# A change to a kernel

A Trainium2 kernel in raw Bass. Each change is traced through the code before it is run; then its result is given, and at the end why.

## The inputs

From the reference program:

~~~python
D_MODEL = 1024
BATCH = 1
SEQ = 512
DEPTH = 1
GRID_W = 64
CTX_LEN = 256
N_HEADS = 16
Q_RANK = 256
KV_RANK = 128
NOPE_DIM = 64
ROPE_DIM = 32
V_DIM = 64
ROPE_THETA = 10000.0
Q_BLOCK = 128
ATTN_SCALE = (NOPE_DIM + ROPE_DIM) ** -0.5
CONV_CH = D_MODEL
CONV_WIDTH = 31
CONV_HALF = CONV_WIDTH // 2
P_HEADS = 8
N_KEYS = 128
N_EXPERTS = N_KEYS * N_KEYS
P_DK = 256
P_TOPK = 16
P_CHUNK = 128
EPS = 1e-6
OFF_Q = 0
OFF_KV = Q_RANK
OFF_CONV = Q_RANK + KV_RANK + ROPE_DIM
OFF_GATE = OFF_CONV + 2 * CONV_CH
N_IN = OFF_GATE + 2 * D_MODEL
DEPTH_2 = 2
N_MIXERS = 2
N_A = (DEPTH_2 + 1) // 2
N_B = DEPTH_2 // 2
A_HEADS = 16
A_QK_DIM = 64
A_V_DIM = 64
A_KV_RANK = 256
IDX_HEADS = 8
IDX_DIM = 64
TOPK_MAX = 256
A_SPLITS = [A_HEADS * A_QK_DIM,
            A_HEADS * A_QK_DIM + A_KV_RANK,
            A_HEADS * A_QK_DIM + A_KV_RANK + IDX_HEADS * IDX_DIM,
            A_HEADS * A_QK_DIM + A_KV_RANK + IDX_HEADS * IDX_DIM + IDX_DIM]
A_IN = A_SPLITS[-1] + IDX_HEADS
def setup_inputs(seed=0):
    out = dict(first_inputs(seed))
    for name, value in second_inputs(seed + 1).items():
        if name != "x":
            out[name + "_2"] = value
    return out
def setup_inputs(seed=0):
    import zlib
    import numpy as np
    out = dict(_drawn_inputs(seed))
    spreads = {}
    factors = {'ctx': 3.555,
     'norm1_g': 5.769,
     'q_norm_g': 8.0,
     'kv_norm_g': 8.0,
     'conv_b': 6.969,
     'conv_ln_g': 5.741,
     'conv_ln_b': 8.0,
     'ada_b_2': 3.517,
     'a_kv_norm_2': 8.0,
     'b_subln_2': 8.0}
    for name, (base, spread) in spreads.items():
        noise = np.random.default_rng([zlib.crc32(name.encode()), seed]).standard_normal(out[name].shape)
        drawn = base * np.exp(spread * noise) if base else spread * noise
        out[name] = __import__('jax').numpy.asarray(drawn.astype(out[name].dtype))
    for name, factor in factors.items():
        out[name] = (out[name] * factor).astype(out[name].dtype)
    return out
~~~

## The kernel

This version passes the check below. Parts that the changes do not touch are left out, as marked.

~~~python
from contextlib import ExitStack
import numpy as np
import concourse.bass as bass
from concourse import mybir
F32 = mybir.dt.float32
F32R = mybir.dt.float32r
U32 = mybir.dt.uint32
ACT = mybir.ActivationFunctionType
ALU = mybir.AluOpType
AX = mybir.AxisListType
P = 128
D = 1024
KC = D // P
T = 512
TC = 256
TB = T // P
KEYS = T + TC
HEADS = 16
PAIRS = HEADS // 2
NOPE, ROPE, VD = 64, 32, 64
QK = NOPE + ROPE
# ... lines 22 to 28 stand in the diff
GB = ND // 32
GI = ND // 64
NORM_TILES = 78
IDX_H = 8
SEL = 128
FF = 4096
EPS1, EPS2 = 1e-6, 1e-5
NEG = -1e30
LOWEST = -3.0e38
TAKEN = -1.0e38
SCALE1 = float(QK) ** -0.5
SCALE2 = 64.0 ** -0.5
IW_SCALE = float(IDX_H) ** -0.5 * 64.0 ** -0.5
ALPHA = 4.0 ** 0.25
LAM_INIT = 0.8 - 0.6 * float(np.exp(-0.3))
BUCKETS = 32
GRID_W = 64
RING = 4
AHEAD = 3
BLOCKS = 8 * PAIRS
EARLY_CONV = 5 * (CONV_W + 1)
R_IN = 0
R_CONV = 1
R_GATE = R_CONV + 4
R_MLA = R_GATE + 4
R_WO = R_MLA + 2
R_PW = R_WO + 2
R_OUT = R_PW + 2
R_PQ = R_OUT + 2
# ... lines 58 to 64 stand in the diff
R_MLP1 = R_AWO + 2
R_DIFF = R_MLP1 + 16
R_BWO = R_DIFF + 6
# ... lines 68 to 78 stand in the diff
MLA_MODS = 32
_cols = {}
_at = 0
for _name, _n in [("c", 8 * 4), ("b_mod", 48), ("ada_b", 96), ("norm1_g", 8), ("norm2_g", 8),
                  ("q_norm_g", 2), ("kv_norm_g", 1), ("conv_w", 8 * CONV_W), ("conv_b", 8),
                  ("conv_ln_g", 8), ("conv_ln_b", 8), ("final_g", 8), ("ln_g", 32), ("ln_b", 32),
                  ("a_kv_norm", 2), ("b_subln", 1)]:
    _cols[_name] = _at
    _at += _n
PACK = _at
BIAS_Z = 640
def build(nc, w_all, w_mods, w_modr, c_rows, x_t, ctx_t, pack, trig, trig_q, sub_keys, rel_bias, bias_hot, b_lambda, w_uv, out):
    gates_dram = nc.dram_tensor("gates_scratch", [16, P, T], F32).ap()
    peer_gate_dram = nc.dram_tensor("peer_gate_scratch", [GB, P, P * 32], F32).ap()
    act_dram = nc.dram_tensor("act_scratch", [CHUNK_ROUNDS, P, RING, ND], F32).ap()
    bias_row_dram = nc.dram_tensor("bias_row_scratch", [HEADS, P, BIAS_Z], F32)
    bias_rows = bias_row_dram.ap()
    with ExitStack() as ctx:
        def sem(name):
            return ctx.enter_context(nc.semaphore(name))
        base = (nc.sbuf_base + 127) // 128 * 128
        def at(kb, name, shape, dt=F32):
            return nc.alloc_sbuf_tensor_at(name, shape, dt, offset=base + int(kb * 1024))
        raw = [at(4 * j, f"raw{j}", [P, 8, P]) for j in range(RING)]
        w_hi = [at(16 + 4 * j, f"w_hi{j}", [P, 8, P], F32R) for j in range(RING)]
        w_lo = [at(32 + 4 * j, f"w_lo{j}", [P, 8, P], F32R) for j in range(RING)]
        mod_in = [at(48 + 4 * j, f"mod_in{j}", [P, D]) for j in range(2)]
        mod_up = [at(kb, f"mod_up{q}", [P, 2, MOD_UP * P]) for q, kb in enumerate((72, 88, 125.5 + 17, 125.5 + 63))]
        X = at(56, "X", [P, KC, T])
        RH = at(72, "RH", [P, KC, T], F32R)
        RL = at(88, "RL", [P, KC, T], F32R)
        sq = [at(104 + 2 * j, f"sq{j}", [P, T]) for j in range(2)]
        root = at(108, "root", [P, T])
        rinv = at(110, "rinv", [P, T])
        t_sb = [at(112 + 2 * j, f"t_sb{j}", [P, T]) for j in range(2)]
        f_sb = [at(116 + 2 * j, f"f_sb{j}", [P, T]) for j in range(2)]
        pk = at(120, "pk", [P, PACK])
        ident = at(122.5, "ident", [P, P])
        ones = at(123, "ones", [P, P])
        MOD = at(123.5, "MOD", [P, MOD_UP, 2])
# ... lines 119 to 123 left out
        psum_row = at(124.5, "psum_row", [P, 4])
# ... lines 125 to 128 left out
        S = 125.5
        ypad = at(S, "ypad", [P, KC, T + 2 * HALF_W])
        KT = [[at(S + kb + 3 * m, f"KT{x}_{m}", [P, KEYS]) for m in range(2)] for x, kb in enumerate((17, 70))]
# ... lines 132 to 136 left out
        CX = at(S + 39, "CX", [P, KC, TC])
        CH = at(S + 47, "CH", [P, KC, TC], F32R)
        CL = at(S + 55, "CL", [P, KC, TC], F32R)
        cqT = at(S + 63, "cqT", [P, 2, T])
        ckvT = at(S + 67, "ckvT", [P, KEYS])
        sig = [at(S + 70 + 2 * j, f"sig{j}", [P, T]) for j in range(2)]
        QT = [[at(kb + 2 * m, f"QT{x}_{m}", [P, T]) for m in range(2)] for x, kb in enumerate((S + 39, 107))]
        VT = at(S + 43, "VT", [P, KEYS])
        Vk = [at(kb, f"Vk{x}", [P, 6, P]) for x, kb in enumerate((S + 46, 104))]
        trig2 = at(S + 80, "trig2", [P, T])
        mrow = at(S + 47, "mrow", [P, T])
        cvec = at(118, "cvec", [P, 8, 32])
        rinvc = at(S + 79, "rinvc", [P, TC])
        Pm = [at(S + kb, f"Pm{j}", [P, KEYS]) for j, kb in enumerate((49, 52, 67))]
        PT = at(S + 55, "PT", [P, 6, T])
        Mg = at(S + 17, "Mg", [P, KC, T])
        gate_sb = at(S + 33, "gate_sb", [P, KC, T])
        VH = at(S + 49, "VH", [P, KC, T], F32R)
        VL = at(S + 65, "VL", [P, KC, T], F32R)
        SK = at(S, "SK", [P, 16, P])
        qs = [at(S + 8 + 2 * j, f"qs{j}", [P, T]) for j in range(2)]
        left = at(S + 12, "left", [P, TB, NK])
        cand = at(S + 14, "cand", [P, TB, 256])
        cand2 = at(S + 18, "cand2", [P, TB, 256])
        hit = at(S + 22, "hit", [P, TB, 256])
        top_v = [at(S + 26 + m / 4, f"top_v{m}", [P, TB, TOPK]) for m in range(2)]
        top_i = [at(S + 26.5 + m / 4, f"top_i{m}", [P, TB, TOPK], U32) for m in range(2)]
        top_f = [at(S + 27 + m / 4, f"top_f{m}", [P, TB, TOPK]) for m in range(2)]
        best = at(S + 27.5, "best", [P, TB, TOPK])
        best_i = at(S + 27.75, "best_i", [P, TB, TOPK], U32)
        half_i = [at(S + 28 + m / 4, f"half_i{m}", [P, TB, TOPK], U32) for m in range(2)]
        half_f = [at(S + 28.5 + m / 4, f"half_f{m}", [P, TB, TOPK]) for m in range(2)]
        zsum = at(S + 29, "zsum", [P, TB * PEER_H])
        zmax = at(S + 29.25, "zmax", [P, TB * PEER_H])
        E = [at(S + 76 + 2 * m, f"E{m}", [P, TB, PEER_H, TOPK]) for m in range(3)]
        crow = at(S + 76, "crow", [P, D])
        sc_sb = [at(S + 32 + 2 * g, f"sc_sb{g}", [P, TB, NK]) for g in range(16)]
        act_out = [at(104 + 2 * c, f"act_out{c}", [P, ND]) for c in range(RING)]
        Gs = [at(S + 16 * j, f"Gs{j}", [P, P, 32]) for j in range(2)]
# ... lines 176 to 193 stand in the diff
        KVH = at(S, "KVH", [P, 2, T], F32R)
        KVL = at(S + 4, "KVL", [P, 2, T], F32R)
        M = [None] + [at(S + 8 + 2 * b, f"M{b + 1}", [P, T], F32R) for b in range(3)]
        ident_r = at(104, "ident_r", [P, P], F32R)
        kvT = at(S + 14, "kvT", [P, 2, T])
        iqT = at(S + 18, "iqT", [P, 4, T])
        ikT = at(S + 26, "ikT", [P, T])
        iwT = at(S + 28, "iwT", [P, T])
        IW = at(S + 30, "IW", [P, TB, IDX_H])
        top8 = at(S + 30.25, "top8", [P, 4, 8])
        score = [None] + [at(S + 31 + 2 * b, f"score{b + 1}", [P, T]) for b in range(3)]
        hotz = at(S + 38, "hotz", [BUCKETS + 1, BIAS_Z])
        relb = at(S + 40.5, "relb", [BUCKETS + 1, HEADS])
        lb_sb = at(S + 34, "lb_sb", [P, 256])
        brow = at(S + 41, "brow", [HEADS, BIAS_Z])
        Tb = [at(S + 14 + 2 * j, f"Tb{j}", [P, T]) for j in range(4)]
        Qa = at(S + 46, "Qa", [P, PAIRS, T])
        Ka = at(S + 62, "Ka", [P, PAIRS, T])
        Va = [at(kb, f"Va{p}", [P, TB, P]) for p, kb in
              enumerate((S + 22, S + 24, S + 28, 106, 112, 114, 116, 118))]
        q2 = [at(kb, f"q2_{j}", [P, T]) for j, kb in enumerate((S + 22, 106))]
        k2 = [at(kb, f"k2_{j}", [P, T]) for j, kb in enumerate((S + 24, 114))]
        vT2 = at(S + 26, "vT2", [P, T])
        v2 = [at(kb, f"v2_{j}", [P, TB, P]) for j, kb in enumerate((S + 28, 118))]
        ss = [at(S + 30 + 2 * j, f"ss{j}", [P, T]) for j in range(2)]
        P2 = [at(S + kb, f"P2_{j}", [P, T]) for j, kb in enumerate((34, 36, 78, 80))]
        E2 = P2 + ss
        PT2 = [at(kb, f"PT2_{j}", [P, TB, T]) for j, kb in enumerate((S + 38, 48))]
        OH = at(S + 46, "OH", [P, KC, T], F32R)
        OL = at(S + 62, "OL", [P, KC, T], F32R)
        HH = at(S, "HH", [P, 16, T], F32R)
        HL = at(S + 32, "HL", [P, 16, T], F32R)
        Y2 = at(S + 64, "Y2", [P, KC, T])
        ps = ctx.enter_context(nc.psum_tensor("ps", [P, 8, T], F32))
        psf = ps[:].rearrange("p b t -> p (b t)")
        def bank(b, n=T):
            return psf[:, b * T:b * T + n]
        def col(name, k=0, n=1):
            c = _cols[name] + k
# ... lines 233 to 268 left out
        act_saved = [sem(f"act_saved{x}") for x in range(2)]
# ... lines 270 to 311 left out
        def product(slot, weight_tiles, out_ap, rhs_pairs, start=True, stop=True):
            last = None
            n = len(weight_tiles)
            for x, (k, (rh, rl)) in enumerate(zip(weight_tiles, rhs_pairs)):
# ... lines 316 to 365 left out
        def dve_total(dve, tl, total, w):
            for k in range(1, KC):
                dve.wait_ge(sq_done, tl["sq"] + k + 1)
                nc.vector.tensor_tensor(total[:, 0:w], sq[0][:, 0:w] if k == 1 else total[:, 0:w],
                                        sq[k % 2][:, 0:w], ALU.add).then_inc(sq_used, 1)
# ... lines 371 to 434 left out
        def dve_centre(dve, tl, src, b=5):
            tl["mean"] += 1
            dve.wait_ge(sums_done, tl["mean"])
            nc.vector.tensor_scalar(rinv[:], bank(b), 1.0 / D, None, ALU.mult)
# ... lines 439 to 461 left out
        def _(sp):
# ... lines 463 to 484 left out
            sp.dma_start(crow[:], bass.AP(c_rows.tensor, 0, [[0, P], [1, D]])).then_inc(crow_in, 16)
# ... lines 486 to 492 left out
            with sp.Fori(R_MLA + 4, R_UV) as r:
                for j in range(RING):
                    weights(r, j)
            for j in range(RING):
                weights(R_UV, j)
            for x in range(2):
                modulation(MLA_MODS + x, x)
            for u in range(3):
                weights(R_UV + 1, u)
            with sp.Fori(0, LATE) as i:
                for c in range(RING):
                    weights(i + (R_UV + 1 + (c + 3) // RING), (c + 3) % RING)
                    modulation(i * 4 + (MLA_MODS + 2 + c), c % 2)
            with sp.Fori(0, MOD_ROUNDS) as q:
                weights(q + (R_D + 1), 3)
                modulation(q * 2 + (MLA_MODS + 4 * LATE + 2), 0)
                weights(q + (R_D + 2), 0)
                weights(q + (R_D + 2), 1)
                modulation(q * 2 + (MLA_MODS + 4 * LATE + 3), 1)
                weights(q + (R_D + 2), 2)
            weights(R_D + MOD_ROUNDS + 1, 3)
            with sp.Fori(R_D + MOD_ROUNDS + 2, R_DSA_IN) as r:
                for j in range(RING):
                    weights(r, j)
            for u in range(3 * RING + 1):
                weights(R_DSA_IN + u // RING, u % RING)
                if u >= 7:
                    modulation(MODX_N - 13 + u, (u - 7) % 2)
            for j in range(1, RING):
                weights(R_DSA_IN + 3, j)
            with sp.Fori(R_DSA_IN + 4, ROUNDS + 1) as r:
                for j in range(RING):
                    weights(r, j)
            for k in range(KC):
                sp.wait_ge(norm_f, NORM_TILES - KC + k + 1)
                sp.dma_start(out[:, k, :], X[:, k, :]).then_inc(out_done, 16)
            sp.wait_ge(out_done, 16 * KC)
        @block.gpsimd
        def _(pool):
            g = nc.gpsimd
            g.memset(cvec[:], 0.0).then_inc(cvec_zero, 1)
            g.memset(ones[:], 1.0)
            g.memset(ident[:], 0.0)
            g.memset(eps[:, 0:1], EPS1)
            g.memset(eps[:, 1:2], EPS2)
            g.memset(ypad[:], 0.0)
            g.iota(iota[:], pattern=[[1, P]], base=0, channel_multiplier=0,
                   allow_small_or_imprecise_dtypes=True).then_inc(iota_made, 1)
            pool.drain()
            g.affine_select(out=ident[:], in_=ident[:], compare_op=ALU.not_equal, fill=1.0, base=0,
                            pattern=[[-1, P]], channel_multiplier=1).then_inc(consts_made, 1)
            with pool.Fori(0, GI) as i:
                for b in range(2):
                    pool.wait_ge(g_evac, 16 * i + 8 * b + 8)
                    pool.dma_start(peer_gate_dram[i * 2 + b],
                                   Gs[b][:].rearrange("p e t -> p (e t)")).then_inc(g_out[b], 16)
            for b in range(2):
                pool.wait_ge(g_out[b], 16 * GI)
            def gather(n):
                if n == 2:
                    for x in range(2):
                        pool.wait_ge(act_saved[x], 32 * CHUNK_ROUNDS)
                if n >= 3:
                    pool.wait_ge(acc_done, n - 2)
                g.indirect_dma_start(UV[n % 3][:], None, w_uv,
                                     bass.IndirectOffsetOnAxis(ap=pair_i[:, n:n + 1], axis=0)).then_inc(uv_in[n % 3], 16)
            gd = peer_gate_dram.rearrange("b p (r x) -> p b r x", x=P)
            for n in range(2):
                gather(n)
            for q in range(CHUNK_ROUNDS + 1):
                if q < CHUNK_ROUNDS:
                    if q >= 2:
                        pool.wait_ge(w_done, RING * (q - 1))
                    pool.dma_start(GL[q % 2][:], gd[:, :, q, :]).then_inc(gl_in[q % 2], 16)
                    for x in range(2):
                        pool.wait_ge(act_saved[x], 32 * (q + 1))
                    pool.dma_start(act_in[q % 2][:], act_dram[q]).then_inc(act_back[q % 2], 16)
                for n in range(max(PER * (q - 1) + 2, 2), min(PER * q + 2, NS)):
                    gather(n)
            for b in range(1, TB):
                pool.wait_ge(ix_scored, b)
                blk = score[b][:, b * P:(b + 1) * P]
                g.affine_select(out=blk, in_=blk, compare_op=ALU.is_ge, fill=LOWEST, base=0,
                                pattern=[[-1, P]], channel_multiplier=1).then_inc(ix_masked, 1)
            pool.wait_ge(bias_out, 16)
            for a in range(2):
                if a:
                    pool.wait_ge(unit_done, RING * R_DIFF)
                for p in range(PAIRS):
                    for m in range(2):
                        if p >= 2:
                            pool.wait_ge(att[a]["mx"], 8 * (p - 1))
                        src = bass.AP(bias_row_dram, (2 * p + m) * P * BIAS_Z + P - 1,
                                      [[BIAS_Z - 1, P], [1, T]])
                        pool.dma_start(Tb[2 * (p % 2) + m][:], src).then_inc(
                            bias_in[2 * (p % 2) + m], 16)
        def act_root_table(act):
            nc.scalar.activation(lam[:, 6:7], eps[:, 0:1], ACT.Sqrt)
        def act_residual_norm(act, tl, r0, layer, which):
            act_root_table(act)
            for n in range(8):
                hi_ahead(act, r0 + n // 4, n % 4)
            act_post(act, tl, layer, which)
        def act_post(act, tl, layer, which):
            act_squares(act, tl, xk, KC, T, act_centred(act, tl))
# ... lines 598 to 632 left out
        def act_selected(act):
            sc, A = nc.scalar, att[0]
            def exponential(u, m):
                w, x, c = (u % TB + 1) * P, 2 * u + m, (2 * u + m) % 4
                act.wait_ge(A["mx"], x + 1)
                sc.activation(E2[x % 6][:, 0:w], E2[x % 6][:, 0:w], ACT.Exp, bias=nmax[:, c:c + 1], scale=-1.0,
                              accum_out=psum_row[:, c:c + 1]).then_inc(A["ex"], 1)
# ... lines 640 to 662 left out
        def act_diff(act):
# ... lines 664 to 680 left out
            def exponentials(u):
                w, c = (u % TB + 1) * P, 2 * u % 4
                for m in range(2):
                    e = E2[(2 * u + m) % 6][:, 0:w]
                    act.wait_ge(A["mx"], 2 * u + m + 1)
                    sc.activation(e, e, ACT.Exp, bias=nmax[:, c + m:c + m + 1], scale=-1.0,
                                  accum_out=psum_row[:, c + m:c + m + 1]).then_inc(A["ex"], 1)
# ... lines 688 to 762 left out
        def _(act):
# ... lines 764 to 795 left out
            for n, (lo, w) in enumerate(((0, T), (T, TC))):
# ... lines 797 to 856 left out
            def exponential(t):
# ... lines 858 to 860 left out
                sc.activation(Pm[t % 3][:], bank(2 * (t % 2), KEYS), ACT.Exp, bias=nmax[:, t % 2:t % 2 + 1],
                              accum_out=psum_row[:, t % 2:t % 2 + 1]).then_inc(exp_done, 1)
# ... lines 863 to 945 left out
            def act_early(r, n, c, split=True):
# ... lines 947 to 949 left out
                act.wait_ge(act_saved[c % 2], 32 * n + 16 * (c // 2))
                sc.activation(act_out[c][:], bank(c, ND), ACT.Gelu).then_inc(up_free, 1)
                act.wait_ge(up_free, RING * n + c + 1 + RING)
                act.dma_start(act_dram[n, :, c, :], act_out[c][:]).then_inc(act_saved[c % 2], 16)
# ... lines 954 to 976 left out
            act.dma_start(crow2[:], bass.AP(c_rows.tensor, D, [[0, P], [1, D]])).then_inc(crow_in, 16)
# ... lines 978 to 995 left out
            with act.Fori(0, LATE - 1) as i:
                for c in range(RING):
                    act_early(i + R_UV, i + EARLY, c)
            def act_w(q, par, c):
                act.wait_ge(w_done, RING * q + c + 1)
                sc.activation(WH[par][:, c, :], wf[c % 2][:], ACT.Copy).then_inc(wh_done, 1)
            def pair_weight(n):
                act.wait_ge(dot_done, n + 1)
                sc.activation(pair_a[:, n % 4:n % 4 + 1], pair_s[:, n:n + 1], ACT.Gelu).then_inc(pair_ready, 1)
                act.wait_ge(pair_ready, 2 * n + 1)
                sc.activation(pair_w[:, n:n + 1], pair_a[:, n % 4:n % 4 + 1], ACT.Copy,
                              scale=pair_g[:, n:n + 1]).then_inc(pair_ready, 1)
            def act_down(q, par, more=True):
                for c in range(RING):
                    hi_ahead(act, q + R_D, c)
# ... lines 1011 to 1013 left out
                    if more and c in DOT_AT:
                        pair_weight(PER * (q + 1) + DOT_AT.index(c))
            for c in range(RING):
                act_early(R_D - 1, CHUNK_ROUNDS - 1, c)
                act_w(0, 0, c)
                if c in DOT_AT:
                    pair_weight(DOT_AT.index(c))
            for q in range(CHUNK_ROUNDS - 1):
                act_down(q, q % 2)
            act_root_table(act)
            act_down(CHUNK_ROUNDS - 1, 1, False)
            for n, k in enumerate(LAST_ORDER):
# ... lines 1026 to 1076 left out
        def dve_retrieve(dve, tl):
# ... lines 1078 to 1080 left out
            def pick(g, r, k0, k1, breaks):
# ... lines 1082 to 1109 left out
                for b in range(TB):
                    v.tensor_tensor(cand[:, b, :].rearrange("p (x y) -> p x y", x=TOPK),
                                    top_v[0][:, b, :].unsqueeze(2).to_broadcast([P, TOPK, TOPK]),
                                    top_v[1][:, b, :].unsqueeze(1).to_broadcast([P, TOPK, TOPK]), ALU.add)
# ... lines 1114 to 1139 left out
                for x in range(2):
                    for b in range(TB):
                        v.tensor_tensor(hit[:, b, :].rearrange("p (x y) -> p x y", x=TOPK),
                                        half_f[x][:, b, :].unsqueeze(2).to_broadcast([P, TOPK, TOPK]),
                                        io16, ALU.is_equal)
                    dve.drain()
                    splits(9 + 3 * x)
                    for b in range(TB):
                        hb = hit[:, b, :].rearrange("p (x y) -> p x y", x=TOPK)
                        v.tensor_tensor(hb, hb, top_f[x][:, b, :].unsqueeze(1).to_broadcast([P, TOPK, TOPK]),
                                        ALU.mult)
                    dve.drain()
                    splits(10 + 3 * x)
                    v.tensor_reduce(E[x][:, :, h, :], hit[:].rearrange("p b (x y) -> p b x y", x=TOPK),
                                    AX.X, ALU.add)
                    dve.drain()
                    splits(11 + 3 * x)
            for j in range(RING):
                lo_ahead(dve, R_PQ, j)
            for i in range(1, 4):
                for j, (k0, k1, breaks) in enumerate(((0, 1, 3), (1, 6, 15), (6, 7, 3), (7, 12, 15))):
                    pick(RING * i - RING + j, R_PQ + 3 * i - 2, k0, k1, breaks)
            for j, (k0, k1, breaks) in enumerate(((0, 1, 3), (1, 8, 15), (8, 9, 3), (9, 16, 15))):
                pick(12 + j, R_UP, k0, k1, breaks)
            bv = E[2][:].rearrange("p b h k -> p (b h) k")
            v.tensor_copy(zmax[:], bv[:, :, 0])
            dve.drain()
            v.tensor_tensor(bv, bv, zmax[:].unsqueeze(2).to_broadcast([P, TB * PEER_H, TOPK]), ALU.subtract)
            dve.drain().then_inc(z_ready, 1)
            dve.wait_ge(z_exp, 1)
            v.tensor_reduce(zsum[:], bv, AX.X, ALU.add)
            dve.drain()
            v.reciprocal(zsum[:], zsum[:])
            dve.drain()
            v.tensor_tensor(bv, bv, zsum[:].unsqueeze(2).to_broadcast([P, TB * PEER_H, TOPK]), ALU.mult)
            for c in range(2):
                lo_ahead(dve, R_UP + 4, c)
            dve.drain()
            for x in range(PARTS):
                tok, rows = slice(P - NS, P), slice(NS * x, NS * x + NS)
                hs = slice(PEER_H // PARTS * x, PEER_H // PARTS * (x + 1))
# ... lines 1181 to 1187 stand in the diff
        def dve_residual_norm(dve, tl, r0, layer, which):
            v = nc.vector
            g0 = 48 * layer + 16
            v.tensor_scalar(gain[:, :, 1], MOD2[:, g0:g0 + 8], 1.0, None, ALU.add)
            dve.drain()
            for n in range(8):
                lo_ahead(dve, r0 + n // 4, n % 4)
                dve.wait_ge(unit_done, RING * r0 + n + 1)
                v.scalar_tensor_tensor(X[:, n, :], bank(n % 4), gain[:, n, 1:2], X[:, n, :], ALU.mult,
                                       ALU.add).then_inc(x_made, 1)
            dve.drain()
            dve_post(dve, tl, layer, which)
        def dve_post(dve, tl, layer, which):
            v = nc.vector
            last = (layer, which) == (1, 1)
            c = (layer * 2 + which) * 8
            if not last:
                s0 = 48 * layer + 24 if which == 0 else 48
                g = gain[:, :, 0]
                v.tensor_scalar(g, MOD2[:, s0 + 8:s0 + 16], 1.0, None, ALU.add)
                dve.drain()
                v.tensor_tensor(shift[:], g, col("ln_b", c, 8), ALU.mult)
                dve.drain()
                v.tensor_tensor(g, g, col("ln_g", c, 8), ALU.mult)
                v.tensor_tensor(shift[:], shift[:], MOD2[:, s0:s0 + 8], ALU.add)
                dve.drain()
            dve_centre(dve, tl, xk, 5 if which == 0 else 0)
            dve_rinv(dve, tl, T)
            if last:
                dve_scaled(dve, tl, xk, KC, T)
            else:
                dve_scaled(dve, tl, xk, KC, T, rhk, rlk)
                for k in range(KC):
                    v.scalar_tensor_tensor(X[:, k, :], X[:, k, :], col("ln_g", c + k), rinv[:],
                                           ALU.mult, ALU.mult)
                dve.drain()
                for k in range(KC):
                    v.tensor_scalar(X[:, k, :], X[:, k, :], col("ln_b", c + k), ALPHA, ALU.add, ALU.mult)
        def bias_block(dve, a, p, m, b):
            if b == 0:
                dve.wait_ge(bias_in[2 * (p % 2) + m], 64 * a + 16 * (p // 2) + 16)
            return Tb[2 * (p % 2) + m][:, (TB - 1 - b) * P:TB * P]
        def dve_selected(dve):
            v, A = nc.vector, att[0]
            def biased(u, m):
# ... lines 1233 to 1238 left out
                v.tensor_tensor_reduce(E2[x % 6][:, 0:w], bank(x % 4, w), tb, -1.0, -LOWEST,
                                       ALU.add, ALU.min, nmax[:, c:c + 1]).then_inc(A["mx"], 1)
            def normalised(u):
                w, c = (u % TB + 1) * P, 2 * u % 4
                dve.wait_ge(A["ex"], 2 * u + 2)
                v.reciprocal(rrow[:, c:c + 2], psum_row[:, c:c + 2])
# ... lines 1245 to 1263 left out
        def dve_diff(dve):
            v, A = nc.vector, att[1]
            def biased(u):
# ... lines 1267 to 1270 left out
                for m in range(2):
                    tb = bias_block(dve, 1, p, m, b)
                    dve.wait_ge(A["s"], 2 * u + m + 1)
                    v.tensor_tensor_reduce(E2[(2 * u + m) % 6][:, 0:w], bank(m, w), tb, -1.0, -LOWEST,
                                           ALU.add, ALU.min, nmax[:, c + m:c + m + 1]).then_inc(A["mx"], 1)
            def normalised(u):
# ... lines 1277 to 1279 left out
                v.reciprocal(rrow[:, c:c + 2], psum_row[:, c:c + 2])
# ... lines 1281 to 1324 left out
        def dve_mlp(dve, tl, a, r0):
            v, L = nc.vector, mlp
            g0 = 48 * a + 40
            v.tensor_scalar(gain[:, :, 1], MOD2[:, g0:g0 + 8], 1.0, None, ALU.add)
            dve.drain()
            for i in range(2):
# ... lines 1331 to 1340 left out
                for n in range(16):
                    lo_ahead(dve, r0 + i * 8 + 4 + n // 4, n % 4)
                    if n % 2:
# ... lines 1344 to 1347 left out
                        else:
                            v.tensor_tensor(Y2[:, d, :], Y2[:, d, :], bank(4 + d % 4), ALU.add).then_inc(L["acc"], 1)
                            dve.drain()
                            v.scalar_tensor_tensor(X[:, d, :], Y2[:, d, :], gain[:, d, 1:2], X[:, d, :],
                                                   ALU.mult, ALU.add).then_inc(x_made, 1)
            dve.drain()
        @block.vector
        def _(dve):
# ... lines 1356 to 1368 left out
            for c in range(2):
                v.tensor_tensor(MOD[:, :, c].rearrange("p (n j) -> p n j", n=4),
                                bank(7).rearrange("p (j n x) -> p n j x", j=4, n=4)[:, :, :, c],
                                col("b_mod", 0, MOD_UP).rearrange("p (n j) -> p n j", n=4), ALU.add)
            dve.drain()
            for c in range(2):
                v.scalar_tensor_tensor(gain[:, :, c], MOD[:, 8:16, c], 1.0, col("norm1_g", 0, 8),
                                       ALU.add, ALU.mult)
# ... lines 1377 to 1399 left out
            for m in range(2):
                v.tensor_tensor(KT[0][m][NOPE:QK, 0:T], t_sb[0][NOPE:QK], t_sb[1][NOPE:QK], ALU.add)
                v.tensor_copy(KT[0][m][NOPE:QK, T:KEYS], ps[NOPE:QK, 6, 0:TC])
            dve.drain().then_inc(in_evac_d, 1)
            def taps(c, lo, hi):
                for t in range(lo, min(hi, CONV_W)):
# ... lines 1406 to 1408 left out
                    if t == 0:
                        dve.wait_ge(tap_done, 32 * c)
                        ins = v.tensor_scalar(acc[:], y, w, pk[:, bass.ds(c + _cols["conv_b"], 1)],
                                              ALU.mult, ALU.add)
                    elif t == 1:
                        ins = v.tensor_scalar(acc[:], y, w, None, ALU.mult)
                    else:
                        dve.wait_ge(tap_done, 32 * c + t - 1)
                        ins = v.scalar_tensor_tensor(acc[:], y, w, acc[:], ALU.mult, ALU.add)
                    ins.then_inc(tap_done, 1)
            def store_conv(c):
                dve.wait_ge(tap_done, 32 * c + CONV_W)
                v.tensor_tensor(ypad[:, c, 0:T], f_sb[0][:], f_sb[1][:], ALU.add).then_inc(tap_done, 1)
# ... lines 1422 to 1459 left out
            def rotated(p, b):
# ... lines 1461 to 1464 left out
                for m in range(2):
                    rows = slice(ROPE * m, ROPE * m + ROPE)
                    ins = v.tensor_tensor(QT[p % 2][m][NOPE:QK], t_sb[0][rows], t_sb[1][rows], ALU.add)
# ... lines 1468 to 1472 left out
            def normalised(t):
                dve.wait_ge(exp_done, t + 1)
                v.reciprocal(rrow[:, t % 2:t % 2 + 1], psum_row[:, t % 2:t % 2 + 1])
# ... lines 1476 to 1519 left out
            v.tensor_tensor(MODX[:, 0:MLA_MODS], MODX[:, 0:MLA_MODS], col("b_mod", MOD_UP, MLA_MODS), ALU.add)
# ... lines 1521 to 1541 left out
            for n in range(8):
# ... lines 1543 to 1550 left out
                v.tensor_tensor(Mg[:, n, :], Mg[:, n, :], f_sb[0][:], ALU.add).then_inc(pw_evac, 1)
# ... lines 1552 to 1554 left out
            v.scalar_tensor_tensor(gain[:, :, 0], MODX[:, 16:24], 1.0, col("norm2_g", 0, 8), ALU.add, ALU.mult)
            for n in range(8):
                lo_ahead(dve, R_OUT + n // 4, n % 4)
                dve.wait_ge(unit_done, RING * R_OUT + n + 1)
                v.scalar_tensor_tensor(X[:, n, :], bank(n % 4), MODX[:, n:n + 1], X[:, n, :],
                                       ALU.mult, ALU.add).then_inc(out_evac, 1)
# ... lines 1561 to 1580 left out
                lo_ahead(dve, R_G + GI, c)
            dve.wait_ge(e_tp, 5)
            for x in range(PARTS):
                v.tensor_copy(xrow[NS * x:NS * x + NS], psf[0:NS, 4 * T:4 * T + D])
            def weigh(q, par, c, loaded):
                if c == 0:
                    dve.wait_ge(gl_in[par], 16 * loaded)
                    dve.wait_ge(act_back[par], 16 * loaded)
                if not (isinstance(q, int) and RING * q + c < 2):
                    dve.wait_ge(wl_done, RING * q + c - 1)
                gl = GL[par][:, :, 32 * c:32 * c + 32]
                v.tensor_tensor(wf[c % 2][:].rearrange("p (b t) -> p b t", b=GB),
                                act_in[par][:, c, :].rearrange("p (b t) -> p b t", b=GB), gl,
                                ALU.mult).then_inc(w_done, 1)
            def weigh_low(q, par, c):
                dve.wait_ge(wh_done, RING * q + c + 1)
                v.tensor_tensor(WL[par][:, c, :], wf[c % 2][:], WH[par][:, c, :].bitcast(F32),
                                ALU.subtract).then_inc(wl_done, 1)
            def in_lo(r, c):
                lo_ahead(dve, r, c)
                n = MODX_N - 8 + RING * (r - R_DSA_IN) + c
                dve_mod(dve, n % 2, n // 2 + 1, MODX[:, n:n + 1], crow2)
            def up_lo(i, c):
                lo_ahead(dve, i + R_UV, c)
                dve_mod(dve, c % 2, i * 2 + (MLA_MODS // 2 + 1 + c // 2),
                        MODX[:, bass.ds(i * 4 + (MLA_MODS + c), 1)], crow2)
            def down_mod(q, y):
                n = MLA_MODS + 4 * LATE + 2 * q + y
                dve_mod(dve, y, n // 2 + 1, MODX[:, n:n + 1], crow2)
            def dot(n):
                dve.wait_ge(uv_in[n % 3], 16 * (n // 3) + 16)
                v.scalar_tensor_tensor(UV[n % 3][:, 0:D], UV[n % 3][:, 0:D], 1.0, xrow[:], ALU.mult, ALU.mult,
                                       accum_out=pair_s[:, n:n + 1]).then_inc(dot_done, 1)
            def gathered(n):
                dve.wait_ge(pair_ready, 2 * n + 2)
                w = pair_w[:, n:n + 1]
                if n:
                    dve.wait_ge(acc_done, n)
                    ins = v.scalar_tensor_tensor(Y[:], UV[n % 3][:, D:2 * D], w, Y[:], ALU.mult, ALU.add)
                else:
# ... lines 1621 to 1630 stand in the diff
                    if loaded is not None:
                        if c % 2 == 0:
                            weigh(q + 1, 1 - par, c, loaded)
                            weigh(q + 1, 1 - par, c + 1, loaded)
                        else:
                            weigh_low(q + 1, 1 - par, c - 1)
                            weigh_low(q + 1, 1 - par, c)
                    if loaded is not None:
                        pair_step(q + 1, c)
                    if mods and c % 2 == 0:
                        down_mod(q, c // 2)
            dve.wait_ge(crow_done, 2)
            with dve.Fori(0, LATE - 1) as i:
                for c in range(RING):
                    up_lo(i, c)
            for c in range(RING):
                up_lo(LATE - 1, c)
                weigh(0, 0, c, 1)
                weigh_low(0, 0, c)
                pair_step(0, c)
# ... lines 1651 to 1656 stand in the diff
                v.scalar_tensor_tensor(X[:, k, :], bank(k), MODX[:, 24 + k:25 + k], X[:, k, :],
                                       ALU.mult, ALU.add).then_inc(x_made, 1)
            v.tensor_tensor(MOD2[:, 0:48], MOD2[:, 0:48], col("ada_b", 0, 48), ALU.add)
            dve.drain()
            v.scalar_tensor_tensor(gain[:, :, 0], MOD2[:, 8:16], 1.0, col("final_g", 0, 8), ALU.add, ALU.mult)
            dve.drain()
            dve_rinv(dve, tl, T)
            dve_scaled(dve, tl, xk, KC, T, rhk, rlk)
            v.tensor_scalar(gain[:, :, 1], col("final_g", 0, 8), ALPHA, None, ALU.mult)
            dve.drain()
            for k in range(KC):
                v.scalar_tensor_tensor(X[:, k, :], X[:, k, :], gain[:, k, 1:2], rinv[:],
                                       ALU.mult, ALU.mult)
            v.memset(relb[BUCKETS:BUCKETS + 1, :], NEG).then_inc(relb_made, 1)
            for n in range(8):
                in_lo(R_DSA_IN + n // 4, n % 4)
            dve.drain()
            v.tensor_tensor(MOD2[:, 48:96], MOD2[:, 48:96], col("ada_b", 48, 48), ALU.add)
            dve.wait_ge(iw_tp, 1)
            v.tensor_copy(IW[:].rearrange("p b h -> p (b h)"), bank(5, TB * IDX_H))
            dve_rinv(dve, tl, T)
            for k in range(2):
                dve_scale(dve, tl, lambda x: kvT[:, x, :], k, T)
            for b in range(1, TB):
                w = (b + 1) * P
                if b == 2:
                    for k in range(2):
                        dve_low(dve, tl, lambda x: KVH[:, x, :], lambda x: KVL[:, x, :], k, T)
                for h in range(IDX_H):
                    n = (b - 1) * IDX_H + h
                    dve.wait_ge(ix_relu, n + 1)
                    if h == 0:
                        v.tensor_scalar(score[b][:, 0:w], sq[n % 2][:, 0:w], IW[:, b, h:h + 1], None,
                                        ALU.mult).then_inc(ix_add, 1)
                    else:
                        v.scalar_tensor_tensor(score[b][:, 0:w], sq[n % 2][:, 0:w], IW[:, b, h:h + 1],
                                               score[b][:, 0:w], ALU.mult, ALU.add).then_inc(ix_add, 1)
                    dve.wait_ge(ix_add, n + 1)
                dve.drain().then_inc(ix_scored, 1)
            dve.wait_ge(ix_masked, TB - 1)
# ... lines 1697 to 1708 left out
            v.tensor_copy(ident_r[:], ident[:])
# ... lines 1710 to 1719 left out
            v.tensor_reduce(lam[:, 0:2], ss[0][:, 0:128].rearrange("p (a b) -> p a b", a=2), AX.X,
                            ALU.add).then_inc(lam_exp, 1)
# ... lines 1722 to 1725 left out
            v.tensor_scalar(lam[:, 4:5], lam[:, 4:5], LAM_INIT, None, ALU.add)
# ... lines 1727 to 1731 left out
        def pe_sources(pe):
            A, main, kv = att[0], slab(RH, RL), slab(KVH, KVL, 0, 2)
            def flip(p):
# ... lines 1735 to 1739 left out
                for c in range(TB):
                    ins = nc.tensor.transpose(bank(2 + p % 2)[:, c * P:(c + 1) * P],
                                              vT2[:, c * P:(c + 1) * P], ident[:])
# ... lines 1743 to 1758 left out
        def pe_selected(pe):
# ... lines 1760 to 1780 left out
            def turn(u, m):
# ... lines 1782 to 1785 left out
                for c in range(b + 1):
                    ins = nc.tensor.transpose(bank(4 + m)[:, c * P:(c + 1) * P],
                                              E2[x % 6][:, c * P:(c + 1) * P], ident[:])
# ... lines 1789 to 1810 left out
        def pe_diff(pe, tl):
# ... lines 1812 to 1833 left out
            def flip(p):
                pe.wait_ge(A["v_ev"], p + 1)
                pe.wait_ge(A["k_ev"], p + 1)
                for c in range(TB):
                    ins = nc.tensor.transpose(bank(2)[:, c * P:(c + 1) * P],
                                              vT2[:, c * P:(c + 1) * P], ident[:])
# ... lines 1840 to 1852 left out
            def turn(u):
# ... lines 1854 to 1857 left out
                for c in range(b + 1):
                    ins = nc.tensor.transpose(bank(4 + u % 2)[:, c * P:(c + 1) * P],
                                              E2[2 * u % 6][:, c * P:(c + 1) * P], ident[:])
# ... lines 1861 to 1929 left out
        def _(pe):
# ... lines 1931 to 1944 left out
            for j in range(4):
                ins = nc.tensor.transpose(bank(7)[:, j * P:(j + 1) * P], mrow[:, j * P:(j + 1) * P], ident[:])
# ... lines 1947 to 1984 left out
            def piece(p, k, b):
# ... lines 1986 to 1998 left out
                else:
                    if k == 6:
                        pe.wait_ge(gen_out, 8 * p + 6)
                    for c in range(4) if k == 6 else range(4, 6):
                        ins = nc.tensor.transpose(bank(b)[:, c % 4 * P:(c % 4 + 1) * P],
                                                  VT[:, c * P:(c + 1) * P], ident[:])
# ... lines 2005 to 2017 left out
            def turn(t, x):
# ... lines 2019 to 2021 left out
                for c in range(3):
                    ins = nc.tensor.transpose(bank(4 + x)[:, c * P:(c + 1) * P],
                                              Pm[t % 3][:, (3 * x + c) * P:(3 * x + c + 1) * P], ident[:])
# ... lines 2025 to 2116 left out
            dense = [(RH[:, k, 0:ND], RL[:, k, 0:ND]) for k in range(KC)]
            def up_one(r, n, c):
                pe.wait_ge(up_free, RING * n + c + 1)
                pe.wait_ge(lo_done, RING * r + c + 1)
                product(c, range(8), bank(c, ND), dense).then_inc(unit_done, 1)
# ... lines 2122 to 2124 left out
            def down(q, par, first=False, last=False):
                for c in range(RING):
                    pe.wait_ge(wl_done, RING * q + c + 1)
                    pe.wait_ge(lo_done, RING * (q + R_D) + c + 1)
                    for d in (4, 5, 6, 7, 0, 1, 2, 3):
                        if first and c == 0 and d < RING:
                            pe.wait_ge(up_free, RING * CHUNK_ROUNDS + d + 1)
                        ins = product(c, (d,), bank(d, ND), [(WH[par][:, c, :], WL[par][:, c, :])],
# ... lines 2133 to 2149 left out
            for m in range(3):
                for b in range(TB):
                    ins = nc.tensor.transpose(bank(4 + m)[:, b * P:(b + 1) * P],
                                              E[m][:, b].rearrange("p h k -> p (h k)"), ident[:])
# ... lines 2154 to 2170 left out
            for k in range(KC):
                o = bank(4 + k // 4)[0:NS, k % 4 * P:(k % 4 + 1) * P]
                mm(o, RH[:, k, ND:T].bitcast(F32), ident[:], start=True, stop=False)
                ins = mm(o, RL[:, k, ND:T].bitcast(F32), ident[:], start=False, stop=True)
            ins.then_inc(e_tp, 1)
            with pe.Fori(0, LATE) as i:
                up(i + R_UV, i + EARLY)
            down(0, 0, True)
            down(1, 1)
            with pe.Fori(1, CHUNK_ROUNDS // 2 - 1) as i:
                for x in range(2):
                    down(2 * i + x, x)
            down(CHUNK_ROUNDS - 2, 0)
            down(CHUNK_ROUNDS - 1, 1, False, True)
            pe.wait_ge(acc_done, NS)
            for k in LAST_ORDER:
                ins = mm(bank(k)[:, ND:T], Y[:, k * P:(k + 1) * P], fold[:], start=True, stop=True)
# ... lines 2188 to 2197 left out
            for b in range(TB):
                ins = nc.tensor.transpose(bank(5)[:, b * IDX_H:(b + 1) * IDX_H],
                                          iwT[0:IDX_H, b * P:(b + 1) * P], ident[0:IDX_H, 0:IDX_H])
# ... lines 2201 to 2250 left out
def kernel(**inputs):
# ... lines 2252 to 2262 left out
    stream = [tiles(w_in[:, 0:384]), tiles(np.concatenate([zeros(D, NOPE), kr, kr[:, swap]], 1))]
    conv = tiles(w_in[:, 416:416 + 2 * D])
    stream.append(np.stack([conv[0:8], conv[8:16]], 1).reshape(16, P, 8, P))
    stream.append(tiles(w_in[:, 416 + 2 * D:416 + 4 * D]))
# ... lines 2267 to 2278 left out
    up, down = (x.reshape(CHUNK_ROUNDS, RING, P, 8, P) for x in (up, down))
# ... lines 2280 to 2283 left out
    stream += [up[n] for n in range(6, CHUNK_ROUNDS)]
    stream += [down[n] for n in range(CHUNK_ROUNDS)]
    wa = a["a_w_in_2"][0]
    ik = wa[:, 1792:1856]
    stream.append(tiles(np.concatenate([wa[:, 1024:1792], ik, ik, wa[:, 1856:1864], zeros(D, P - 8)], 1)))
# ... lines 2289 to 2291 left out
    stream.append(np.stack([tiles(wa[:, 0:D]), ukuv], 1).reshape(16, P, 8, P))
# ... lines 2293 to 2304 left out
    stream.append(np.stack([tiles(wb[:, D * x:D * (x + 1)]) for x in (1, 0, 2)], 1).reshape(24, P, 8, P))
# ... lines 2306 to 2312 left out
    w_modr = rest.T.reshape(MODX_N, P, D)
# ... lines 2314 to 2322 left out
    arrays = {
        "w_all": w_all, "w_mods": w_mods, "w_modr": w_modr,
        "c_rows": np.concatenate([a["c"].reshape(1, D), a["c_2"].reshape(1, D)], 0),
# ... lines 2326 to 2340 left out
    return np.ascontiguousarray(got.transpose(1, 0, 2).reshape(D, T).T).reshape(1, T, D)
~~~

## The check

Each version is built for the chip and then run in the instruction-level simulator with its race detector on. The run must end, and the outputs must be finite and agree with the reference within bounds. A version can fail by a data race, a semaphore race, a deadlock, NaN or inf, wrong values, a read of memory that it has not written, or a refusal by the build. The simulator fills memory that was never written with NaN and refuses most reads of bytes that still belong to an earlier tile.

## Change 1, to the kernel above

~~~diff
--- before.py
+++ after.py
@@ -22,7 +22,7 @@
 CONV_W = 31
 HALF_W = CONV_W // 2
 PEER_H, TOPK, NK = 8, 16, 128
-NS = 64
+NS = 128
 ND = T - NS
 PARTS = P // NS
 PER = NS // 32
@@ -58,7 +58,7 @@
 R_UP = R_PQ + 10
 R_G = R_UP + 5
 R_UV = R_G + GI + 1
-R_D = R_UV + 13
+R_D = R_UV + 14
 R_DSA_IN = R_D + 32
 R_DSA = R_DSA_IN + 2
 R_AWO = R_DSA + 4
@@ -68,11 +68,11 @@
 R_MLP2 = R_BWO + 2
 ROUNDS = R_MLP2 + 16
 CHUNK_ROUNDS = NK // RING
-DOT_AT = (0, 2)
-ACC_AT = (1, 3)
+DOT_AT = (0, 1, 2, 3)
+ACC_AT = (0, 1, 2, 3)
 EARLY = 12 + GI
 LATE = CHUNK_ROUNDS - EARLY
-MOD_ROUNDS = 18
+MOD_ROUNDS = 16
 LAST_ORDER = (4, 0, 1, 2, 3, 5, 6, 7)
 MOD_UP = 16
 MODX_N = 32 + 96
@@ -176,18 +176,18 @@
         A1 = [at(S + 32 + 4 * j, f"A1_{j}", [P, 8, P]) for j in range(4)]
         B1 = [at(S + 48 + 4 * j, f"B1_{j}", [P, 8, P]) for j in range(4)]
         ET = [at(S + 70 + 2 * m, f"ET{m}", [P, T]) for m in range(3)]
-        act_in = [at(S + 7 * j, f"act_in{j}", [P, RING, ND]) for j in range(2)]
-        GL = [at(S + 14 + 7 * j, f"GL{j}", [P, GB, P]) for j in range(2)]
-        WH = [at(S + 28 + 7 * j, f"WH{j}", [P, RING, ND], F32R) for j in range(2)]
-        WL = [at(S + 42 + 7 * j, f"WL{j}", [P, RING, ND], F32R) for j in range(2)]
-        UV = [at(kb, f"UV{j}", [P, 2 * D]) for j, kb in enumerate((S + 56, 112, 104))]
+        act_in = [at(S + 6 * j, f"act_in{j}", [P, RING, ND]) for j in range(2)]
+        GL = [at(S + 12 + 6 * j, f"GL{j}", [P, GB, P]) for j in range(2)]
+        WH = [at(S + 24 + 6 * j, f"WH{j}", [P, RING, ND], F32R) for j in range(2)]
+        WL = [at(S + 36 + 6 * j, f"WL{j}", [P, RING, ND], F32R) for j in range(2)]
+        UV = [at(kb, f"UV{j}", [P, 2 * D]) for j, kb in enumerate((S + 48, 112, 104))]
         pair_i = at(S + 64, "pair_i", [P, NS], U32)
         pair_g = at(S + 64 + NS / 256, "pair_g", [P, NS])
         pair_s = at(S + 64 + NS / 128, "pair_s", [P, NS])
         pair_w = at(S + 64 + 3 * NS / 256, "pair_w", [P, NS])
         pair_a = at(S + 64 + NS / 64, "pair_a", [P, 4])
         fold = at(S + 64.0625 + NS / 64, "fold", [P, NS])
-        wf = [at(S + 65.5 + 1.75 * j, f"wf{j}", [P, ND]) for j in range(2)]
+        wf = [at(S + 56 + 1.5 * j, f"wf{j}", [P, ND]) for j in range(2)]
         Y = at(S + 69, "Y", [P, D])
         xrow = at(S + 73, "xrow", [P, D])
         crow2 = at(S + 77, "crow2", [P, D])
@@ -1181,7 +1181,7 @@
                 of = lambda m: E[m][tok, TB - 1, hs, :].rearrange("p h k -> p (h k)")
                 v.scalar_tensor_tensor(pair_s[rows], of(0), float(NK), of(1), ALU.mult, ALU.add)
                 v.tensor_copy(pair_g[rows], of(2))
-            v.tensor_tensor(fold[:], ident[:, 0:NS], ident[:, NS:P], ALU.add)
+            v.tensor_copy(fold[:], ident[:])
             dve.drain()
             v.tensor_copy(pair_i[:], pair_s[:])
             dve.drain()
@@ -1621,10 +1621,10 @@
                     ins = v.tensor_scalar(Y[:], UV[n % 3][:, D:2 * D], w, None, ALU.mult)
                 ins.then_inc(acc_done, 1)
             def pair_step(r, c):
-                if c in ACC_AT:
-                    gathered(PER * r + ACC_AT.index(c))
-                if c in DOT_AT:
-                    dot(PER * r + DOT_AT.index(c))
+                n = PER * r + c
+                if n:
+                    gathered(n - 1)
+                dot(n)
             def down_lo(q, par, loaded=None, mods=False):
                 for c in range(RING):
                     lo_ahead(dve, q + R_D, c)
@@ -1651,6 +1651,7 @@
             for q in range(CHUNK_ROUNDS - 1):
                 down_lo(q, q % 2, (q + 1) // 2 + 1, q < MOD_ROUNDS)
             down_lo(CHUNK_ROUNDS - 1, 1)
+            gathered(NS - 1)
             dve.wait_ge(unit_done, RING * R_DSA_IN)
             dve.wait_ge(e_tp, 6)
             for k in LAST_ORDER:
~~~

### Trace

1. Hunks in order.
 - `NS` 64 to 128. Derived: `ND` 448 to 384, `PARTS` 2 to 1, `PER` 2 to 4, `GB` 14 to 12, `GI` 7 to 6.
 - `R_D` becomes `R_UV + 14`.
 - `DOT_AT`, `ACC_AT` become all four positions, and `MOD_ROUNDS` becomes 16.
 - `act_in`, `GL`, `WH`, `WL`, `UV[0]` and `wf` are re-packed.
 - `fold` becomes a copy of `ident`.
 - `pair_step` does `gathered(n - 1)` then `dot(n)` at each c. It touches `uv_in`, `dot_done`, `pair_ready`, `acc_done`.
 - A final `gathered(NS - 1)` is added after the last `down_lo`.

2. Round constants. `EARLY = 12 + GI` is 18 and `LATE` is 14. `R_UV = R_G + 7`, so `R_D = R_G + 21`; before it was R_G + 8 + 13, the same. The stream has `up[n] for n in range(6, CHUNK_ROUNDS)`: up[18] stands 12 rounds after up[6], and R_UV − 12 = R_G − 5 = `R_UP`, as before (19 − 13 = 6). The stream and its indices agree.

3. SP order. The `LATE` loop's last trip, i = 13, loads slot 3 of R_UV + 14 = R_D and slots 0 to 2 of R_D + 1. The next loop begins with `weights(q + (R_D + 1), 3)`, so nothing is skipped. Modulations: 32 + 56 + 2·16 = 120 = `MODX_N` − 8, where `in_lo` continues. The counts fit.

4. Space. ND·4 bytes is 1.5 KiB, so a RING of them is 6 KiB. `act_in` occupies S..S+12, `GL` (12·128·4 = 6 KiB each) S+12..24, `WH` S+24..36, `WL` S+36..48, `UV[0]` S+48..56, `wf` S+56..59. `pair_i` is at S+64, `pair_g` 64.5, `pair_s` 65, `pair_w` 65.5, `pair_a` 66, `fold` 66.0625..66.5625, and `Y` starts at S+69. No overlap within this set.

5. Do the moved buffers collide with `A1`, `B1` or `Gs`? `UV[0]` lies on B1_0 and B1_1, `wf` on B1_2. Pool reaches `gather(0)` only after `pool.wait_ge(g_out[b], 16 * GI)`. Each of those stores waited for `g_evac`, up to 16·5 + 16 = 96. That count covers the last gate evacuation, so the matmuls that fed it are done. `weigh` writes `wf` only after `dve.wait_ge(gl_in[par], 16 * loaded)`, whose DMA Pool issues after the same waits. These orders hold on the printed lines; the increment of `g_evac` itself is left out.

6. `fold` and the row split. With PARTS = 1, `tok` is slice(0, 128), `rows` is slice(0, 128), and `hs` covers 8 heads of 16, giving 128 columns for `pair_s`. `fold` is [P, 128], and an identity is the fold when no halves are added. `mm(bank(k)[:, ND:T], ...)` writes 128 columns. `xrow` takes `psf[0:128, 4*T:4*T+D]`, two banks. A [128, 128] `tensor_copy` in SBUF is legal. The `ND`-wide pieces and the 128 leftover columns fill the bank of 512.

7. Pair pipeline, first trips on DVE. The block before `down_lo` runs, for each c, `up_lo(LATE - 1, c)`, `weigh(0, 0, c, 1)`, `weigh_low(0, 0, c)`, `pair_step(0, c)`. Before the change, with DOT_AT (0, 2), this block did dot(0) and dot(1) only. Now:
 - c = 0: dot(0).
 - c = 1: gathered(0), dot(1).
 - c = 2: gathered(1), dot(2).
 - c = 3: gathered(2), dot(3).
 dot(2) and dot(3) have moved into the block. dot(2) waits `uv_in[2]` ≥ 16.

8. What does `gather(2)` need? `if n == 2: for x in range(2): pool.wait_ge(act_saved[x], 32 * CHUNK_ROUNDS)`, that is 1024 on each semaphore. `UV[2]` at 104 shares bytes with `act_out`, so the wait guards real memory. `act_saved[c % 2]` receives 16 per `act_early`, so 32 per round and semaphore, 1024 only after all 32 rounds. For x = 1 the last 16 comes from c = 3 of n = 31. Its DMA is `act.dma_start(act_dram[n, :, c, :], act_out[c][:])`, issued from ACT.

9. Where is that store in ACT's program? The block is, for c in 0..3: `act_early(R_D - 1, CHUNK_ROUNDS - 1, c)`, `act_w(0, 0, c)`, and `if c in DOT_AT: pair_weight(DOT_AT.index(c))`. Under the new tuple:
 - c = 0: pair_weight(0) waits dot_done ≥ 1.
 - c = 1: pair_weight(1) waits dot_done ≥ 2. gather(1) has no `act_saved` wait, so this can pass.
 - c = 2: `act_early` issues its store into act_saved[0], which can reach 1024. Then pair_weight(2) waits `dot_done` ≥ 3.
 - c = 3: `act_early` would issue the store for act_saved[1], but only after pair_weight(2).

10. Can dot_done reach 3 by another route? Only `dot` increments it, once per n, so the third is dot(2). dot(2) waits uv_in[2]; its slot 2 is filled first by gather(2), since `uv_in[n % 3]` takes n = 2, 5, and so on. gather(2) waits act_saved[1] ≥ 1024, which stands at 1008 until ACT issues c = 3. ACT waits for dot(2). The cycle is ACT → DVE → Pool → ACT, and each instruction stream is in program order. The hidden first lines of `act_early` cannot supply the missing 16, because its store follows on the printed line.

11. Does `lo_ahead` matter? Its body is left out. Whether the low part for c = 3 is made earlier or not, PE could at best finish the c = 3 product; ACT still does not reach the `Gelu` of c = 3. The cycle is independent of it. In the old version pair_weight(1) at c = 2 needed only dot(1) from gather(1), and dot(2) came in `down_lo` after ACT's four stores, so the old order was free of this loop.

12. Remaining places. Pool at q = 1 gathers 2..5, and gather(5) needs acc_done ≥ 3, which gathered(2) supplies at c = 3 of the block; `down_lo` comes after. The last trip q = 32 gathers 126 and 127. The added `gathered(127)` brings acc_done to 128 for `pe.wait_ge(acc_done, NS)`. Whether `lb_sb` at S+34, now on `WH[1]`, is loaded late enough rests on left-out lines. None of it is met before the cycle.

13. Weighing. Layout, round indices and shapes hold up where printed. The cycle of steps 8 to 10 is certain on every schedule, with ACT stuck in pair_weight(2), DVE in dot(2) and Pool in gather(2). No earlier race or refusal shows in the printed lines. The forecast is a deadlock.

Verdict before the run: it deadlocks (chance of passing: 3 in 100).

### Result

The version deadlocked.

~~~text
DeadlockException: Deadlock detected!
simulate(): machine quiescent with 18 timeline(s) still parked — deadlock:
  core 0 I-10103: parked on SemWait { wait: SyncWait { sync_type: semaphore, id: 190, ant_name: Some("uv_in2"), wait_mode: sem_ge_imm, wait_value: Some(16), wait_reg: None }, receive_overhead_ns: 7 }
  core 0 I-18702: parked on SemWait { wait: SyncWait { sync_type: semaphore, id: 180, ant_name: Some("up_free"), wait_mode: sem_ge_imm, wait_value: Some(132), wait_reg: None }, receive_overhead_ns: 29 }
  core 0 I-25485: parked on SemWait { wait: SyncWait { sync_type: semaphore, id: 108, ant_name: Some("lo_done"), wait_mode: sem_ge_reg, wait_value: None, wait_reg: Some("SP_tmp_547") }, receive_overhead_ns: 0 }
[cut]
~~~

## Trying a fix

Steps 8 to 10 already found it. The parked wait for `uv_in2` at 16 is `dot(2)`; `up_free` at 132 fits PE's first `down` at d = 3, one `Gelu` short. The message is cut. The repair must let ACT issue its c = 3 store before `pair_weight(2)`.

~~~diff
--- before.py
+++ after.py
@@ -1017,6 +1017,8 @@
                 act_early(R_D - 1, CHUNK_ROUNDS - 1, c)
                 act_w(0, 0, c)
-                if c in DOT_AT:
-                    pair_weight(DOT_AT.index(c))
+                if c < 2:
+                    pair_weight(c)
+            for n in range(2, PER):
+                pair_weight(n)
             for q in range(CHUNK_ROUNDS - 1):
                 act_down(q, q % 2)
~~~

After c = 3 stores, `gather(2)` and `dot(2)` can run; DVE's `weigh(0, 0, 3, 1)` then frees `act_w(0, 0, 3)`, and `pair_weight(2)` serves `gathered(2)` before `dot(3)`. All four pair weights still precede `act_down`. PE at 132 likely had finished the c = 3 product, so its operands do not need `dot(2)`. The remaining risk is a second fault hidden so far, such as `lb_sb` landing on `WH[1]` too early, or a left-out constant; passing remains likelier. Chance of passing: 75 in 100.

The patched version passed the check.

The run confirms the order: with ACT's c = 3 store ahead of `pair_weight(2)`, the block finishes, and no fault behind it shows; the patched version was not run on a chip. The patch cures the fault and keeps every line of change 1. It gives up only `pair_weight(2)`'s place before `act_early` and `act_w` of c = 3. "The repair must let ACT issue" is too strong: moving `UV[2]` off `act_out` and dropping the guard would be another place to mend, if 8 KiB can be found for it, which the printed lines do not show.

## Why change 1 failed

The rule is the code's own waits in program order: an instruction that a stream has not reached gives no increment. Before change 1, ACT needed only `dot(0)` and `dot(1)` in this block, and `dot(2)` stood in `down_lo`. The Trainium skill's "Debugging Trainium Hangs" names unsatisfiable semaphore waits as a cause of hangs. A chip would hang too (not run).

The trace in hindsight. Steps 8 to 10 decided the case and hold. The printed part of the message shows the DVE side of the cycle, not the ACT and Pool waits.

Step 11 is false in "PE could at best finish the c = 3 product". The parked 132 likely shows PE beyond it, in `down(0, 0, True)`, having passed the `up_free` waits 129 to 131. The cycle is unaffected.

Steps 5 and 12 left doubts on unprinted lines: the `g_evac` increment and the load of `lb_sb` over `WH[1]`. The patched version keeps every placement of change 1 and passes, so the check finds no fault there.

To carry over. When a change moves consumer steps earlier in a stream, follow each newly early wait through the producer's guard (here `if n == 2`). Check that no increment the guard needs is issued only after a wait on that same consumer, directly or through another stream.
